# A change to a kernel

A Trainium2 kernel in raw Bass. Each change is traced through the code before it is run; then its result is given, and at the end why.

## The inputs

From the reference program:

~~~python
D_MODEL = 1024
BATCH = 1
SEQ = 256
DEPTH = 2
DEC_BATCH = 8
DEC_SEQ = 1
PAST_LEN = 1024
PAGE_SIZE = 128
BRANCH_W = D_MODEL // 2
HEAD_DIM = 64
ROPE_THETA = 500000.0
EPS = 1e-6
NEG = -1e30
FORCE = 1e9
Q_BLOCK = 128
HG_HEADS = 4
HG_K = BRANCH_W // HG_HEADS
HG_V = BRANCH_W // HG_HEADS
HG_CHUNK = 64
DSA_HEADS = BRANCH_W // HEAD_DIM
DSA_KV_HEADS = 2
IDX_HEADS = 8
IDX_DIM = 64
DSA_TOPK = 256
NSA_HEADS = BRANCH_W // HEAD_DIM
NSA_KV_HEADS = 2
CMP_BLOCK = 32
CMP_STRIDE = 16
CMP_HIDDEN = HEAD_DIM
SEL_BLOCK = 64
SEL_TOPN = 16
WINDOW = 512
DSA_KV_W = DSA_KV_HEADS * HEAD_DIM
NSA_KV_W = NSA_KV_HEADS * HEAD_DIM
IN_SPLITS = (
    HG_HEADS * HG_K, HG_HEADS * HG_K, HG_HEADS * HG_V, BRANCH_W,
    DSA_HEADS * HEAD_DIM, DSA_KV_W, DSA_KV_W, IDX_HEADS * IDX_DIM, IDX_DIM, IDX_HEADS, BRANCH_W,
    NSA_HEADS * HEAD_DIM, NSA_KV_W, NSA_KV_W, NSA_KV_W, NSA_KV_W, NSA_KV_W, NSA_KV_W, NSA_HEADS * 3, BRANCH_W,
    D_MODEL, D_MODEL, D_MODEL,
)
def setup_inputs(seed: int = 0) -> dict:
    key = jax.random.key(seed)
    ks = jax.random.split(key, 20)
    nrm = lambda k, shape, scale: scale * jax.random.normal(k, shape, jnp.float32)
    n_pages = PAST_LEN // PAGE_SIZE
    n_used = DEC_BATCH * n_pages
    n_phys = n_used + (n_used + 3) // 4
    page_table = jax.random.permutation(ks[2], n_phys)[:n_used].reshape(DEC_BATCH, n_pages).astype(jnp.int32)
    wc = min(WINDOW, PAST_LEN)
    return {
        'x_prompt': nrm(ks[0], (BATCH, SEQ, D_MODEL), 1.0),
        'x_sample': nrm(ks[1], (DEC_BATCH, DEC_SEQ, D_MODEL), 1.0),
        'cache_kv': nrm(ks[3], (DEPTH, n_phys, PAGE_SIZE, CACHE_W), 1.0),
        'page_table': page_table,
        'state_win': nrm(ks[4], (DEPTH, DEC_BATCH, wc, WIN_W), 1.0),
        'state_hgrn': nrm(ks[5], (DEPTH, DEC_BATCH, HG_HEADS, HG_K, HG_V), 0.3),
        'norm_g': 1.0 + nrm(ks[6], (DEPTH, D_MODEL), 0.02),
        'w_in': nrm(ks[7], (DEPTH, D_MODEL, IN_COLS), D_MODEL ** -0.5),
        'hgrn_lb_logits': nrm(ks[8], (DEPTH, HG_HEADS * HG_K), 0.5),
        'hgrn_onorm_g': 1.0 + nrm(ks[9], (DEPTH, HG_HEADS * HG_V), 0.02),
        'dsa_qk_norm_g': 1.0 + nrm(ks[10], (DEPTH, 2, HEAD_DIM), 0.02),
        'dsa_idx_k_norm_g': 1.0 + nrm(ks[11], (DEPTH, IDX_DIM), 0.02),
        'nsa_qk_norm_g': 1.0 + nrm(ks[12], (DEPTH, 4, HEAD_DIM), 0.02),
        'nsa_cmp_pe': nrm(ks[13], (DEPTH, 2, CMP_BLOCK, HEAD_DIM), 0.1),
        'nsa_cmp_w1': nrm(ks[14], (DEPTH, 2, CMP_BLOCK * HEAD_DIM, CMP_HIDDEN), (CMP_BLOCK * HEAD_DIM) ** -0.5),
        'nsa_cmp_b1': nrm(ks[15], (DEPTH, 2, CMP_HIDDEN), 0.01),
        'nsa_cmp_w2': nrm(ks[16], (DEPTH, 2, CMP_HIDDEN, HEAD_DIM), CMP_HIDDEN ** -0.5),
        'w_branch': nrm(ks[17], (DEPTH, 3, BRANCH_W, D_MODEL), BRANCH_W ** -0.5),
        'w_out': nrm(ks[18], (DEPTH, D_MODEL, D_MODEL), D_MODEL ** -0.5),
    }
def setup_inputs(seed=0):
    import zlib
    import numpy as np
    out = dict(_drawn_inputs(seed))
    spreads = {}
    factors = {'hgrn_onorm_g': 5.776,
     'dsa_qk_norm_g': 7.088,
     'dsa_idx_k_norm_g': 6.094,
     'nsa_qk_norm_g': 4.405,
     'nsa_cmp_pe': 5.228,
     'nsa_cmp_b1': 43.758}
    for name, (base, spread) in spreads.items():
        noise = np.random.default_rng([zlib.crc32(name.encode()), seed]).standard_normal(out[name].shape)
        drawn = base * np.exp(spread * noise) if base else spread * noise
        out[name] = jnp.asarray(drawn.astype(out[name].dtype))
    for name, factor in factors.items():
        out[name] = (out[name] * factor).astype(out[name].dtype)
    return out
~~~

## The kernel

This version passes the check below. Parts that the changes do not touch are left out, as marked.

~~~python
import numpy as np
import concourse.bass as bass
from concourse import mybir
from contextlib import ExitStack
F32 = mybir.dt.float32
I32 = mybir.dt.int32
ALU = mybir.AluOpType
ACT = mybir.ActivationFunctionType
AXX = mybir.AxisListType.X
D = 1024
LP = 256
NS = 8
# ... lines 13 to 18 left out
HD = 64
# ... lines 20 to 239 left out
def hybrid_step(nc, x_cols, pages_kv, page_table, state_win, win_k, win_v, state_hgrn, weights, small_w, cmp_w1,
                const, gate_rows, y_cols, z_keys, z_vals, p_hgrn, s_win, s_hgrn):
    ctx = ExitStack()
    with ctx:
# ... lines 244 to 320 left out
        AT = at(25472, 3, 4, 128)
# ... lines 322 to 372 left out
        lvl = K("levels").rearrange("p (l t) -> p l t", l=8).bitcast(I32)
        causal = K("causal")
        ps = ctx.enter_context(nc.psum_tensor("ps", [128, 8, 512], F32))
# ... lines 376 to 453 left out
        cosb = lambda n: K("cos").unsqueeze(1).to_broadcast([128, n, LT])
        sinb = lambda n: K("sin").unsqueeze(1).to_broadcast([128, n, LT])
        halves = (slice(0, HD), slice(HD, 128))
        HEADS = (0, 4, 1, 5, 2, 6, 3, 7)
        eight = [slice(32 * h, 32 * h + NS) for h in range(4)]
        all4 = slice(0, 96 + NS)
        quarter = [slice(32 * h, 32 * h + 32) for h in range(4)]
        seq_cols = slice(LP, LT)
# ... lines 462 to 486 left out
        def load_index_keys(engine, l, pair, pages):
            for i in range(NPG):
                for h in range(2):
                    if (2 * pair + h, i) in pages:
                        engine.dma_start(ikT[halves[h], pair, i * PAGE:(i + 1) * PAGE], page_of("index", l, pages[2 * pair + h, i]))\
# ... lines 492 to 512 left out
        def _(sp):
# ... lines 514 to 516 left out
            for l in range(DEPTH):
                l1 = bass.ds(l, 1)
                def send(name):
# ... lines 520 to 523 left out
                    if at_ >= NSLOT:
# ... lines 525 to 527 left out
                        elif old[0] == "m":
# ... lines 529 to 619 left out
        def _(pool):
# ... lines 621 to 625 left out
            for l in range(DEPTH):
# ... lines 627 to 642 left out
                for u, h2 in enumerate(halves):
                    for kv, z in enumerate((Z_NCK, Z_NCV)):
                        for g, h in enumerate(halves):
# ... lines 646 to 685 left out
        def _(pe):
# ... lines 687 to 697 left out
            for l in range(DEPTH):
                def project(name, only=None):
# ... lines 700 to 704 left out
                    for j, job in enumerate(jobs):
# ... lines 706 to 732 left out
                        elif job[0] == "S":
# ... lines 734 to 756 left out
                    last.then_inc(grp_p.sem, grp_p.mark(f"ss {name}"))
                for name in FRONT:
                    if name in SLAB_OF:
                        project(name)
                    else:
                        group(name)
                project("hf0")
                group("ss nq")
                project("hf1")
                project("hq0", 0)
                pe.wait_ge(grp_v.sem, grp_v(l, "zr nq"))
                for t in range(3):
                    n = 128 if t < 2 else NS
                    cols = slice(t * 128, t * 128 + n)
                    for i, z in enumerate((Z_DV, Z_NSV, Z_NWV)):
                        last = nc.tensor.transpose(ps[0:n, 2 + t, 128 * i:128 * i + 128], Z[:, z, cols], ident)
                last.then_inc(rows_p.sem, rows_p.mark("rows"))
                project("hq0", 1)
                pe.wait_ge(rows_a.sem, rows_a(l, "rows"))
                for t in range(2):
                    last = nc.tensor.transpose(ps[:, 2, t * NH:t * NH + NH], Z[0:NH, Z_IW, t * 128:t * 128 + 128], ident[0:NH, 0:NH])
                last.then_inc(pidx_p.sem, pidx_p.mark("iw"))
                def dots(n):
                    if n >= 2:
                        pe.wait_ge(pidx_a.sem, pidx_a(l, f"relu {n - 2}"))
                    h = HEADS[n]
                    r, j, bank = halves[h // 4], h % 4, 4 + n % 2
                    mm(ps[:, bank, 0:128], Z[r, Z_IQ + j, 0:128], Z[r, Z_IK, 0:128], start=True, stop=True)
                    mm(ps[:, bank, 128:384], Z[r, Z_IQ + j, 128:256], Z[r, Z_IK, 0:256], start=True, stop=True)\
                        .then_inc(pidx_p.sem, pidx_p.mark(f"dot {n}"))
                def key_scores(pair):
                    for i in range(2):
                        pe.wait_ge(ik_in[pair][i], (l + 1) * NPG * 16)
                    for i, h2 in enumerate(halves):
                        last = mm(ps[h2, 6, :], QI[:, pair * ROWS:(pair + 1) * ROWS], ikT[:, pair, i * 512:i * 512 + 512],
                                  start=(pair == 0), stop=(pair == 3))
                    last.then_inc(skey_p.sem, skey_p.mark(f"dot {pair}"))
                dots(0)
                dots(1)
                pe.wait_ge(sidx_v.sem, sidx_v(l, "iwd"))
                iwd = iwD.rearrange("p s h -> p (s h)")
                mm(ps[0:NS, 3, 0:64], ones[0:NS, 0:NS], iwd, start=True, stop=True)
                mm(ps[0:NS, 3, 64:128], Z[0:HD, Z_IK, seq_cols], QF[0:HD, 0, :], start=True, stop=True)
                for h2 in halves:
                    last = mm(ps[h2, 6, 0:NS], iwd, ones[0:NS, 0:NS], start=True, stop=True)
                last.then_inc(sidx_p.sem, sidx_p.mark("iwb"))
                pe.wait_ge(pidx_a.sem, pidx_a(l, "iw"))
                pe.wait_ge(sidx_a.sem, sidx_a(l, "new"))
                dots(2)
                dots(3)
                project("hq1", 0)
                dots(4)
                dots(5)
                pe.wait_ge(sidx_v.sem, sidx_v(l, "iws"))
                key_scores(0)
                dots(6)
                dots(7)
                project("hq1", 1)
                pe.wait_ge(pidx_a.sem, pidx_a(l, f"relu {NH - 1}"))
                key_scores(1)
                project("hi0")
                key_scores(2)
                project("hi1", 0)
                key_scores(3)
                project("hi1", 1)
                gates = iter(GATE_JOBS)
                mixes = iter(range(NMIX))
                def arrived(name):
                    slot, use, dmas = SLOT_AT[name]
                    pe.wait_ge(slab_in[slot], (l * SLOT_DMAS[slot] + dmas) * 16)
                    return slab_view(name)
                def mix(bank, after=None):
                    n = next(mixes)
                    if after is not None:
                        pe.wait_ge(mx_a.sem, mx_a(l, f"m {after}"))
                    a, d = n // KD, n % KD
                    v = arrived(f"m{a}{d // 2}")
                    for k in range(KD):
                        last = mm(ps[:, bank, 0:LT], v[:, k, (d % 2) * 128:(d % 2) * 128 + 128], hT[:, k, :], start=(k == 0), stop=(k == KD - 1))
                    last.then_inc(mx_p.sem, mx_p.mark(f"m {n}"))
# ... lines 837 to 842 stand in the diff
                        last = mm(ps[:, 2 + t, h * 128:h * 128 + 128], kT[:, h, t * 128:t * 128 + 128], Zq[:, h, t * 128:t * 128 + 128], start=True, stop=True)
                last.then_inc(hg_p.sem, hg_p.mark("a diag"))
                pe.wait_ge(sidx_a.sem, sidx_a(l, "relu"))
                for q in range(4):
                    h2 = halves[q // 2]
                    last = mm(ps[eight[q], 7, 0:NQ], iwS[h2], RI[h2, (q % 2) * NQ:(q % 2) * NQ + NQ], start=True, stop=True)
                last.then_inc(sidx_p.sem, sidx_p.mark("flat"))
                for i in range(8):
                    pe.wait_ge(hg_v.sem, hg_v(l, f"m {i}"))
                    b = 4 if i % 2 == 0 else 2
                    m = M_[:, i % 2, :].rearrange("p (h t) -> p h t", h=4)
                    if i < 7:
                        if i:
# ... lines 856 to 863 stand in the diff
                    last.then_inc(hg_p.sem, hg_p.mark(f"a {i}"))
                    project(*next(gates))
                project(*next(gates))
                pe.wait_ge(hg_v.sem, hg_v(l, "a 6"))
                pe.wait_ge(sidx_v.sem, sidx_v(l, "flat"))
                pe.wait_ge(hg_a.sem, hg_a(l, "far"))
                pe.wait_ge(proj_free, l * NJOB + JOB_AT["hi1", 0] + 4)
                for h in range(4):
                    c = slice(h * 128, h * 128 + 128)
                    mm(ps[:, 6, c], HV[:, 0, c], AT[:, 0, h, :], start=True, stop=True)
                    mm(ps[:, 7, c], HV[:, 0, c], AT[:, 2, h, :], start=True, stop=False)
                    last = mm(ps[:, 7, c], HV[:, 1, c], AT[:, 1, h, :], start=False, stop=True)
                last.then_inc(hg_p.sem, hg_p.mark("o"))
                project(*next(gates))
                pe.wait_ge(hg_v.sem, hg_v(l, "m 8"))
                kf = M_[:, 0, :].rearrange("p (h t) -> p h t", h=4)
                for t in range(2):
                    for h in range(4):
                        last = nc.tensor.transpose(ps[:, 2 + t, h * 128:h * 128 + 128], kf[:, h, t * 128:t * 128 + 128], ident)
                last.then_inc(hg_p.sem, hg_p.mark("kfT"))
                for h in range(4):
                    last = mm(ps[eight[h], 5, 0:128], kT[:, h, seq_cols], ident, start=True, stop=True)
                last.then_inc(hg_p.sem, hg_p.mark("kd"))
                project(*next(gates))
                pe.wait_ge(hg_a.sem, hg_a(l, "kfT"))
                kft = M_[:, 1, :].rearrange("p (t c) -> p t c", t=2)
                for h in range(4):
                    c = slice(h * 128, h * 128 + 128)
                    mm(ps[:, 4, c], kft[:, 0, c], HV[:, 0, c], start=True, stop=False)
                    last = mm(ps[:, 4, c], kft[:, 1, c], HV[:, 1, c], start=False, stop=True)
                last.then_inc(hg_p.sem, hg_p.mark("sfin"))
                for h in range(4):
                    last = mm(ps[eight[h], 2, 0:NS], Zq[:, h, seq_cols], kT[:, h, seq_cols], start=True, stop=True)
                last.then_inc(hg_p.sem, hg_p.mark("qk"))
                project(*next(gates))
                pe.wait_ge(S_in, l * 16 + 16)
                pe.wait_ge(hg_v.sem, hg_v(l, "dqk"))
                pe.wait_ge(hg_a.sem, hg_a(l, "kd"))
                for s in range(NS):
                    for h in range(4):
                        mm(ps[eight[h], 5, 128:256], FQ[:, h, s * NS:(s + 1) * NS], S[:, s, h, :], start=(s == 0), stop=False)
                for h in range(4):
                    last = mm(ps[eight[h], 5, 128:256], dqk[eight[h], :], HVs[eight[h], :], start=False, stop=True)
                last.then_inc(hg_p.sem, hg_p.mark("od"))
                def outer(i):
                    for h in range(4):
                        last = mm(ps[:, (2, 3, 6, 7)[h], :], HK[eight[h], :], VD[eight[h], 4 * i:4 * i + 4, :], start=True, stop=True)
                    last.then_inc(hg_p.sem, hg_p.mark(f"kv {i}"))
                pe.wait_ge(hg_v.sem, hg_v(l, "vd"))
                outer(0)
                pe.wait_ge(hg_a.sem, hg_a(l, "od"))
                nc.tensor.transpose(ps[:, 4, all4], od[all4], ident[all4, all4]).then_inc(hg_p.sem, hg_p.mark("odT"))
                mix(0)
                pe.wait_ge(hg_v.sem, hg_v(l, "sn 0"))
                outer(1)
                pe.wait_ge(hg_a.sem, hg_a(l, "sq"))
                for i in range(3):
                    last = mm(ps[:, (4, 5, 1)[i], 0:352], ones, HSQ[:, i * 352:(i + 1) * 352], start=True, stop=True)
                last.then_inc(hg_p.sem, hg_p.mark("ss"))
                def scores(a, t):
                    _, zq, zk = attn[a]
                    for j in range(4):
                        for g, r in enumerate(halves):
                            q = Z[r, zq + j, t * 128:t * 128 + 128]
                            if t == 0:
                                last = mm(ps[:, g, j * 128:j * 128 + 128], q, Z[r, zk, 0:128], start=True, stop=True)
                            else:
                                last = mm(ps[:, 2 + 2 * g + j // 2, (j % 2) * 256:(j % 2) * 256 + 256], q, Z[r, zk, 0:256], start=True, stop=True)
                    last.then_inc(at_p.sem, at_p.mark(f"s {a}{t}"))
                pe.wait_ge(hg_a.sem, hg_a(l, "ln ss"))
                mixed(0)
                scores(0, 0)
                pe.wait_ge(hg_v.sem, hg_v(l, "sn 1"))
                scores(0, 1)
                mix(6)
                mix(7)
                mix(6, after=1)
                for a in range(3):
                    for t in range(2):
                        for g in range(2):
# ... lines 944 to 951 left out
                    for t in range(2):
# ... lines 953 to 959 left out
                        for kb in range(t + 1):
                            for g, r in enumerate(halves):
# ... lines 962 to 981 left out
                for t in range(2):
                    for h in (0, 4, 1, 5, 2, 6, 3, 7):
                        r, j = halves[h // 4], h % 4
# ... lines 985 to 997 left out
                for t in range(2):
                    for g, r in enumerate(halves):
# ... lines 1000 to 1005 left out
                for c in range(3):
                    if c:
                        pe.wait_ge(cp_v.sem, cp_v(l, f"gb {c - 1}"))
                    for j in range(4):
                        r = slice(32 * j, 32 * j + 24)
# ... lines 1011 to 1062 left out
                for a, (h, c) in enumerate(((halves[0], 0), (halves[1], 0), (halves[0], NS))):
# ... lines 1064 to 1081 left out
                mm(ps[halves[1], 3, 0:NSEL], PTc[0:NCS, :], K("cover", NCS), start=True, stop=True).then_inc(dc_p.sem, dc_p.mark("imp"))
# ... lines 1083 to 1086 left out
                mm(ps[halves[1], 3, 0:NSEL], K("group_sum")[halves[1], :], dr[halves[1], 0:NSEL], start=True, stop=True)\
# ... lines 1088 to 1152 left out
        def _(act):
# ... lines 1154 to 1162 left out
            for l in range(DEPTH):
# ... lines 1164 to 1178 left out
                def evacuate(name, only=None):
                    for j, job in enumerate(SLAB_OF[name][2]):
# ... lines 1181 to 1194 left out
                        if name == "ikw":
                            b, i, _ = SQUARES[Z_IK]
                            for h in halves:
# ... lines 1198 to 1223 left out
                for name in FRONT[2:]:
                    if name in SLAB_OF:
                        evacuate(name)
                    elif name[:2] == "ss":
# ... lines 1228 to 1281 left out
                copy(AT[:, 2, :, :], ps[:, 6, :].rearrange("p (h t) -> p h t", h=4)).then_inc(hg_a.sem, hg_a.mark("far"))
# ... lines 1283 to 1297 left out
                silu_gates(slice(0, 2))
# ... lines 1299 to 1324 left out
                for a in range(3):
                    for t, g in GH:
# ... lines 1327 to 1329 left out
                        elif t:
# ... lines 1331 to 1340 left out
                silu_gates(slice(2, 3))
# ... lines 1342 to 1362 left out
                for g, r in enumerate(halves):
# ... lines 1364 to 1369 left out
                def shift(p):
                    act.wait_ge(pg_p.sem, pg_p(l, f"u {2 * p + 1}"))
                    lo, hi = halves
# ... lines 1373 to 1392 left out
                for th in range(2):
                    copy(SW[0:ROWS, 256 * th:256 * th + 256], ps[halves[th], 2, 0:256], SCALE)
# ... lines 1395 to 1429 left out
        def _(ve):
# ... lines 1431 to 1454 left out
            def lower_bounds():
# ... lines 1456 to 1459 left out
                TT(lbl[:, 0:DEPTH, :], logits, st[:, 0:4].unsqueeze(1).to_broadcast([128, DEPTH, 4]), ALU.subtract).then_inc(lb_v, 1)
# ... lines 1461 to 1465 left out
                TT(lbl[:, 0:DEPTH, :], lbl[:, 0:DEPTH, :], st[:, 4:8].unsqueeze(1).to_broadcast([128, DEPTH, 4]), ALU.mult)
# ... lines 1467 to 1473 left out
            for l in range(DEPTH):
# ... lines 1475 to 1507 left out
                for g, h in enumerate(halves):
                    hh = slice(4 * g, 4 * g + 4)
# ... lines 1510 to 1520 left out
                TT(iwD, Z[0:NH, Z_IW, seq_cols].unsqueeze(2).to_broadcast([NH, NS, NH]), i8.unsqueeze(1).to_broadcast([NH, NS, NH]), ALU.mult)\
                    .then_inc(sidx_v.sem, sidx_v.mark("iwd"))
                ve.memset(QI, 0.0)
                ve.drain()
                qi = QI.rearrange("p (a x) -> p a x", a=4)
                for u, h2 in enumerate(halves):
                    for g, h in enumerate(halves):
                        TC(qi[h2, :, u * NH + 4 * g:u * NH + 4 * g + 4], Z[h, Z_IQ:Z_IQ + 4, LP + u:LT:2].rearrange("p j a -> p a j"))
                ve.wait_ge(sidx_p.sem, sidx_p(l, "iwb"))
                STT(iwS, ps[:, 6, 0:NS], IW_SCALE, K("own_s"), ALU.mult, ALU.mult)
                ve.drain().then_inc(sidx_v.sem, sidx_v.mark("iws"))
                for n, h in enumerate(HEADS):
                    ve.wait_ge(pidx_a.sem, pidx_a(l, f"relu {n}"))
                    for t, c in enumerate((slice(0, 128), slice(128, 384))):
                        STT(acc[:, c], RL[:, n % 2, c], iwP[:, t, h:h + 1], causal[:, c] if n == 0 else acc[:, c], ALU.mult, ALU.add)
                    ve.drain().then_inc(pidx_v.sem, pidx_v.mark(f"acc {n}"))
                def top_keys(c):
                    for _ in range(TOPK_P // 8):
                        nc.vector.max(top8[:, :], acc[:, c])
                        ve.drain()
                        nc.vector.match_replace(acc[:, c], top8[:, :], acc[:, c], taken)
                        ve.drain()
                ve.wait_ge(sidx_a.sem, sidx_a(l, "new"))
                TT(i2, i2, iwB[0:NS, :], ALU.mult)
                ve.drain()
                TT(i2, i2, K("seq_rows", NS), ALU.mult)
                ve.drain()
                ve.memset(scores_in[0:96, NQ:NQ + 1], taken)
                RED(scores_in[eight[3], NQ:NQ + 1], i2, AXX, ALU.add)
                ve.drain().then_inc(sidx_v.sem, sidx_v.mark("new"))
                top_keys(slice(0, 128))
                ve.wait_ge(hg_a.sem, hg_a(l, "gates"))
                for h in range(4):
                    TS(kT[:, h, :], kT[:, h, :], lb1[:, h:h + 1], None, ALU.mult)
                    TS(fT[:, h, :], fT[:, h, :], lb1[:, h:h + 1], lb[:, h:h + 1], ALU.mult, ALU.add)
                ve.memset(AT[:, 0:2, :, :], 0.0)
                ve.drain().then_inc(hg_v.sem, hg_v.mark("f"))
                top_keys(slice(128, 384))
                TS(msk, acc, taken, NEG, ALU.not_equal, ALU.mult)
                ve.drain()
                TT(msk, msk, causal, ALU.add)
                ve.drain().then_inc(pidx_v.sem, pidx_v.mark("mask"))
                ve.wait_ge(hg_a.sem, hg_a(l, "ln"))
                for h in range(4):
                    nc.vector.tensor_tensor_scan(cb[:, h, :], K("chunk_reset"), D_[:, h, :], 0.0, ALU.mult, ALU.add)
                ve.drain()
                DE = (E_, D_)
                q, k = Z[:, Z_HQ:Z_HQ + 4, 0:LP], kT[:, :, 0:LP]
                tot = cb.rearrange("p h (c t) -> p h c t", c=4)[:, :, :, 63]
                def decays(i):
                    d = DE[i % 2]
                    if i <= 6:
                        w = 1 << i
                        b = cb.rearrange("p h t -> p (h t)").rearrange("p (n z w) -> p n z w", z=2, w=w)
                        o = d.rearrange("p h t -> p (h t)").rearrange("p (n z w) -> p n z w", z=2, w=w)
                        mid = b[:, :, 0, w - 1:w].to_broadcast([128, 1024 // (2 * w), w])
                        TT(o[:, :, 0, :], mid, b[:, :, 0, :], ALU.subtract)
                        if i < 6:
                            TT(o[:, :, 1, :], b[:, :, 1, :], mid, ALU.subtract)
                        else:
                            TC(o[:, :, 1, :], b[:, :, 1, :])
                    else:
                        b = cb.rearrange("p h (c t) -> p h c t", c=4)
                        o = d.rearrange("p h (c t) -> p h c t", c=4)
                        T = lambda c: tot[:, :, c:c + 1].to_broadcast([128, 4, 64])
                        m = 4 if i == 8 else 2
                        TT(o[:, :, 0:m, :], tot[:, :, 0:m].unsqueeze(3).to_broadcast([128, 4, m, 64]), b[:, :, 0:m, :], ALU.subtract)
                        if i == 7:
                            TC(o[:, :, 2, :], b[:, :, 2, :])
                            TT(o[:, :, 3, :], b[:, :, 3, :], T(2), ALU.add)
                            ve.drain()
                            TT(o[:, :, 0, :], o[:, :, 0, :], T(1), ALU.add)
                        else:
                            TT(st[:, 0:4], tot[:, :, 3], tot[:, :, 2], ALU.add)
                            ve.drain()
                            TT(st[:, 4:8], st[:, 0:4], tot[:, :, 1], ALU.add)
                            TT(o[:, :, 2, :], o[:, :, 2, :], T(3), ALU.add)
                            TT(o[:, :, 1, :], o[:, :, 1, :], st[:, 0:4].unsqueeze(2).to_broadcast([128, 4, 64]), ALU.add)
                            ve.drain()
                            TT(o[:, :, 0, :], o[:, :, 0, :], st[:, 4:8].unsqueeze(2).to_broadcast([128, 4, 64]), ALU.add)
                    ve.drain().then_inc(hg_v.sem, hg_v.mark(f"d {i}"))
                def merge(i, banks, level):
                    ve.wait_ge(hg_p.sem, hg_p(l, "a diag" if i < 0 else f"a {i}"))
                    rest()
                    for t in range(2):
                        nc.vector.copy_predicated(AT[:, t, :, :], lvl[:, level:level + 1, :].to_broadcast([128, 4, 128]),
                                                  ps[:, banks + t, :].rearrange("p (h t) -> p h t", h=4))
                    ve.drain().then_inc(hg_v.sem, hg_v.mark("a diag" if i < 0 else f"a {i}"))
                def left_out(rounds):
                    for n in rounds:
                        x = unsorted if n else scores_in
                        nc.vector.max(sorted_[all4, 8 * n:8 * n + 8], x[all4])
                        ve.drain()
                        if n < TOPK_S // 8 - 1:
                            nc.vector.match_replace(unsorted[all4], sorted_[all4, 8 * n:8 * n + 8], x[all4], taken)
                            ve.drain()
                def best_of_pairs():
                    for a in (0, 2):
                        TC(pairs_[eight[a]], sorted_[eight[a + 1]])
                    ve.drain()
                    for a, best in ((0, ALU.max), (2, ALU.min)):
                        STT(sorted_[eight[a]], pairs_[eight[a]], -1.0, sorted_[eight[a]], ALU.mult, best)
                    ve.drain()
                def sort_pairs():
                    r, x, o = slice(0, 64 + NS), sorted_, pairs_
                    d = NQ // 2
                    while d:
                        xs, os = (v[r].rearrange("p (n z d) -> p n z d", z=2, d=d) for v in (x, o))
                        TT(os[:, :, 0, :], xs[:, :, 0, :], xs[:, :, 1, :], ALU.max)
                        TT(os[:, :, 1, :], xs[:, :, 0, :], xs[:, :, 1, :], ALU.min)
                        ve.drain()
                        x, o, d = o, x, d // 2
                def threshold():
                    one = eight[0]
                    TC(pairs_[one], sorted_[eight[2]])
                    for q in (1, 2):
                        ve.memset(scores_in[quarter[q], NQ:NQ + 1], -taken)
                    ve.drain()
                    STT(pairs_[one], pairs_[one], -1.0, sorted_[one], ALU.mult, ALU.max)
                    ve.drain()
                    RED(tkv[one, 0:1], pairs_[one], AXX, ALU.min)
                    ve.drain()
                    for q in range(1, 4):
                        TC(tkv[eight[q], 0:1], tkv[one, 0:1])
                    ve.drain()
                def compared(step):
                    if step == 0:
                        TS(dropped[all4], scores_in[all4], sgn[all4], tkv[all4, 0:1], ALU.mult, ALU.is_lt)
                    if step == 1:
                        TS(equal[all4], scores_in[all4], sgn[all4], tkv[all4, 0:1], ALU.mult, ALU.is_equal)
                    if step == 2:
                        ve.drain()
                        RED(tkv[all4, 2:3], dropped[all4], AXX, ALU.add)
                    if step == 3:
                        ve.drain()
                        RED(tkv[all4, 3:4], equal[all4], AXX, ALU.add)
                def limits(step):
                    one, counts = eight[0], tkv[0:NS, 4:12].rearrange("p (k q) -> p q k", q=4)
                    ve.drain()
                    if step == 0:
                        for q in range(4):
                            TC(counts[:, q, :], tkv[eight[q], 2:4])
                    if step == 1:
                        RED(tkv[one, 1:2], tkv[one, 4:12], AXX, ALU.add)
                    if step == 2:
                        TS(tkv[one, 1:2], tkv[one, 1:2], float(TOPK_S - 4 * (NQ + 1)), None, ALU.add)
                    if 3 <= step <= 5:
                        q = step - 2
                        TT(tkv[one, 3 + q:4 + q], tkv[one, q if q == 1 else 2 + q:q + 1 if q == 1 else 3 + q], tkv[one, 7 + q:8 + q], ALU.subtract)
                    if step == 6:
                        for q in range(1, 4):
                            TC(tkv[eight[q], 1:2], tkv[one, 3 + q:4 + q])
                def dropped_ties(step):
                    ve.drain()
                    if step == 0:
                        nc.vector.tensor_tensor_scan(rank[all4], ones[all4, 0:1].to_broadcast([96 + NS, NQ + 1]), equal[all4], 0.0, ALU.mult, ALU.add)
                    if step == 1:
                        STT(equal[all4], rank[all4], tkv[all4, 1:2], equal[all4], ALU.is_gt, ALU.mult)
                    if step == 2:
                        TT(dropped[all4], dropped[all4], equal[all4], ALU.add)
                        ve.drain().then_inc(sidx_v.sem, sidx_v.mark("left out"))
                decays(0)
                for i in range(9):
                    if i < 8:
                        decays(i + 1)
                    if 2 <= i <= 5:
                        left_out([i - 2])
                    ve.wait_ge(hg_a.sem, hg_a(l, f"e {i}"))
                    m = M_[:, i % 2, :].rearrange("p (h t) -> p h t", h=4)
                    if i == 8:
# ... lines 1691 to 1702 left out
                    elif i <= 7:
# ... lines 1704 to 1708 left out
                TT(VD[all4], HVs[all4].unsqueeze(1).to_broadcast([96 + NS, NS, 128]),
                   K("own_32")[all4].unsqueeze(2).to_broadcast([96 + NS, NS, 128]), ALU.mult).then_inc(hg_v.sem, hg_v.mark("vd"))
# ... lines 1711 to 1734 left out
                def out_of_psum(a, t):
                    ve.wait_ge(at_p.sem, at_p(l, f"o {a}{t}"))
                    o, c = ps[:, 6 + t, :].rearrange("p (j t) -> p j t", j=4), slice(t * 128, t * 128 + 128)
                    last = TT(Y[:, 1, :, c], o, Y[:, 1, :, c], ALU.mult) if a == 0 else TC(OC[:, a, :, c], o)
                    last.then_inc(at_v.sem, at_v.mark(f"ev {a}{t}"))
                def normalised(a):
                    for t, g in GH:
# ... lines 1742 to 1746 left out
                        TT(x, x, st[:, 16 + c:20 + c].unsqueeze(2).to_broadcast([128, 4, n]), ALU.mult)
# ... lines 1748 to 1773 left out
                for t in range(2):
                    for g in range(2):
                        STT(SC[:, t, 4 * g:4 * g + 4], ps[:, 4 + 2 * g + t, 0:4 * NCP].rearrange("p (h c) -> p h c", h=4), SCALE,
                            K("cmp_add")[:, t * NCP:(t + 1) * NCP].unsqueeze(1).to_broadcast([128, 4, NCP]), ALU.mult, ALU.add)
# ... lines 1778 to 1781 left out
                TT(scb, scb, st[:, 0:16].unsqueeze(2).to_broadcast([128, 16, NCP]), ALU.subtract).then_inc(cp_v.sem, cp_v.mark("s"))
# ... lines 1783 to 1787 left out
                TT(scb, scb, st[:, 32:48].unsqueeze(2).to_broadcast([128, 16, NCP]), ALU.mult)
                ve.drain()
                TT(SC, SC, K("cmp_mul").rearrange("p (t c) -> p t c", t=2).unsqueeze(2).to_broadcast([128, 2, NH, NCP]), ALU.mult)\
# ... lines 1791 to 1799 left out
                for g, r in enumerate(halves):
# ... lines 1801 to 1815 left out
                def join(p):
                    ve.wait_ge(dc_a.sem, dc_a(l, f"hb {p}"))
                    x = ps[:, 6 + p % 2, :].rearrange("p (x n g) -> p x n g", x=4, g=2)
                    lo, hi = halves
# ... lines 1820 to 1862 left out
                lo = halves[1]
# ... lines 1864 to 1880 left out
                STT(x, dr[lo, 0:NSEL - 1].unsqueeze(2).to_broadcast([ROWS, NSEL - 1, SB]), NEG, x, ALU.mult, ALU.add)
# ... lines 1882 to 1904 left out
                for gg, r in enumerate(halves):
# ... lines 1906 to 1988 left out
~~~

## The check

Each version is built for the chip and then run in the instruction-level simulator with its race detector on. The run must end, and the outputs must be finite and agree with the reference within bounds. A version can fail by a data race, a semaphore race, a deadlock, NaN or inf, wrong values, a read of memory that it has not written, or a refusal by the build. The simulator fills memory that was never written with NaN and refuses most reads of bytes that still belong to an earlier tile. The race detector takes semaphore waits and drains, with what follows from them, as order. Queue order serves between TensorE's matmuls and transposes, except in the row-tile case below; on another engine it does not order a compute instruction's write after an earlier compute instruction's read, whatever the distance. It also counts as data races, when nothing orders them, two engines on one PSUM bank and 32-partition quadrant, reads included; two matmuls from different row tiles of one tiling mode into one bank and quadrant; and two Pool instructions in which different Q7 cores both read or both write the same 16 partitions, the cores being counted from each operand's start partition. A wait on an engine's compute instruction covers its earlier compute instructions. Most reads of SBUF or PSUM bytes last written under another tensor's name are refused, padding included.

## Change 1, to the kernel above

~~~diff
--- before.py
+++ after.py
@@ -837,6 +837,12 @@
                 def mixed(n):
                     pe.wait_ge(mx_a.sem, mx_a(l, f"m {n}"))
                 Zq = Z[:, Z_HQ:Z_HQ + 4, :]
+                def level_blocks(i):
+                    if i < 5:
+                        return [(h, h) for h in halves]
+                    if i == 5:
+                        return [(slice(r, r + 32), slice(r + 32, r + 64)) for r in (0, 64)]
+                    return [(halves[0], halves[1])]
                 pe.wait_ge(hg_v.sem, hg_v(l, "f"))
                 for t in range(2):
                     for h in range(4):
@@ -856,8 +862,10 @@
                             pe.wait_ge(hg_v.sem, hg_v(l, f"a {i - 2}" if i >= 2 else "a diag"))
                         for t in range(2):
                             for h in range(4):
-                                x = m[:, h, t * 128:t * 128 + 128]
-                                last = mm(ps[:, b + t, h * 128:h * 128 + 128], x, x, start=True, stop=True)
+                                for s, q in level_blocks(i):
+                                    x = m[:, h, t * 128 + s.start:t * 128 + s.stop]
+                                    y = m[:, h, t * 128 + q.start:t * 128 + q.stop]
+                                    last = mm(ps[s, b + t, h * 128 + q.start:h * 128 + q.stop], x, y, start=True, stop=True)
                     else:
                         for h in range(4):
                             last = mm(ps[:, 6, h * 128:h * 128 + 128], m[:, h, 0:128], m[:, h, 128:256], start=True, stop=True)
~~~

### Trace

1. The diff, hunk by hunk.
 - Hunk 1 adds `level_blocks(i)`: i<5 gives (0:64, 0:64) and (64:128, 64:128); i=5 gives (0:32, 32:64) and (64:96, 96:128); i=6 gives (0:64, 64:128).
 - Hunk 2 replaces each 128×128 product in banks `b + t` (4,5 for even i, 2,3 for odd i) by one or two smaller products into `ps[s, b + t, h * 128 + q...]`. No semaphore, wait or increment changes. The names `s`, `q`, `y` are bound in the loop.

2. Do the blocks hold every element that the merge needs? `decays(i)` uses w = 1<<i and pairs the first w positions of each 2w group with the second w. At i=0 groups are 2 wide and at i=4 they are 32 wide, all inside a 64-wide half. At i=5 the sources are 0:32 and 64:96, the targets 32:64 and 96:128. At i=6 the source is 0:64 and the target 64:128. These are exactly the listed blocks, provided that the `levels` mask has the same structure, which its use per level indicates.

3. Is the orientation right? `AT` is the moving operand of `mm(ps[:, 6, c], HV[:, 0, c], AT[:, 0, h, :]...)`, so its partitions are source positions. The matmul computes `lhsT.T @ rhs`, so `x` (slice s) sets the output partitions and `y` (slice q) the columns. Source on partitions and target on columns agree.

4. Operand legality. x is 128 partitions by 64 or 32 columns, y the same. Outputs start at partition 0 or 64, with 64 or 32 partitions, and stay within one bank: the largest column end is 3*128+128 = 512. The widths match: at i=5, 32 by 32; at i=6, 64 by 64.

5. Can two of these matmuls collide in a bank? Every one contracts over all 128 partitions, so no two use different row tiles. The outputs at partitions 0 and 64 are different column tiles on different quadrants, which the Trainium skill's PSUM page allows in one bank. TensorE order serves for the rest.

6. Does `start=True` harm a neighbour? It clears written-bits over a bank and the written quadrants, not data. Each product here is a single start/stop matmul, so no open sum is lost.

7. Semaphores: `last` after the loops is the final block of h=3, t=1, and `last.then_inc(hg_p.sem, hg_p.mark(f"a {i}"))` still fires once per level. Matmuls complete in program order, so it covers all of them. Reuse of banks is still held by `a {i - 2}` or `a diag`: i=1 waits for `a diag` (banks 2,3), i=2 for `a 0`, i=6 for `a 4`.

8. What does the merge read? `copy_predicated` takes all of `ps[:, banks + t, :]`, 128×512, while the level now writes only some. At i=1, 3, 5 banks 2,3 are full from the diagonal products, which cover four times 128 columns. At i=5 the unwritten partitions 32:64 and 96:128 hold older finite values. All are under the name `ps`, so no foreign tensor is read.

9. Banks 4,5 at i=0 of layer 0 are harder. Earlier printed writers are `dots`, columns 0:128 and 128:384 on all partitions, and the rows transposes, columns 0:384. Off-diagonal parts of columns 384:512 (partitions 0:64 at 448:512, partitions 64:128 at 384:448) have no printed writer. The lines of `project` and `group` and the kernel's start are left out, so whether they cover it is undecided.

10. If those bytes were NaN, would they reach a result? The mask is zero there at levels 0, 2 and 4, and at level 6 columns 448:512 on partitions 0:64 are written before being selected. `copy_predicated` leaves `AT` unchanged where the mask is zero, and `ve.memset(AT[:, 0:2, :, :], 0.0)` supplies the zeros. Nothing non-finite enters `AT`; only a refusal of the masked read itself could fail.

11. Rebound names: `q` was already a loop name, and `s` is set again by `for s in range(NS)` before its use. The comprehensions inside `level_blocks` keep their own names.

12. Weighing: masks, orientation, tiles and semaphores hold. The riskiest access is the first merge's read of bank 4,5 columns 384:512, closed in value by the predicate and the `AT` memset, though a refusal as unwritten stays possible. The forecast is a narrow pass, with an unwritten read as the alternative.

Verdict before the run: it passes the check (chance of passing: 56 in 100).

### Result

The version read memory that it had not written, or went out of bounds.

~~~text
RuntimeError: Attempt to read data for psum tensor ps (id: 1) accessed memory that's partially uninitialized
~~~

## Trying a fix

Step 9 names it: psum tensor ps (id: 1) is likely partially uninitialized in banks 4 and 5, columns 384:512, at merge 0. Merge 0 reads 128 by 512, so level 0 must write whole squares once; banks 2 and 3 already get them from "a diag".

~~~diff
--- before.py
+++ after.py
@@ -839,4 +839,6 @@
                 Zq = Z[:, Z_HQ:Z_HQ + 4, :]
                 def level_blocks(i):
+                    if i == 0:
+                        return [(slice(0, 128), slice(0, 128))]
                     if i < 5:
                         return [(h, h) for h in halves]
~~~

Level 0 now writes four 128-column squares over all partitions of banks 4 and 5, so merges 0, 2, 4 and 6 read only written bytes; levels 1 to 6 keep their smaller blocks. Waits and marks are unchanged, and the level 0 products are those of the passing kernel. What remains is a mask of another shape than the blocks, or a left-out reader; both look unlikely, so a pass is expected. Chance of passing: 90 in 100.

The patched version passed the check.

The run confirms that the bytes left unwritten at level 0 were the refused ones; it was not run on a chip. The patch cures the fault and gives up the block cut at i=0 alone, which is eight whole products again. The try's "level 0 must write whole squares once" is too strong: `merge` could instead read just the written blocks. "Likely" covered the left-out writers. The calls of `merge`, which give the banks, are left out too; that level 0 is read from banks 4 and 5 is inferred from `b` and the wait on `a {i}`, and the passing run fits it.

## Why change 1 failed

The rule is the check's: most reads of never-written memory are refused, here even where a predicate discards the value. Before the change the eight 128×128 products of level 0 filled both banks before the first `merge` read them, so no earlier writer was needed, and levels 2, 4 and 6 found them full. On a chip the zero mask should drop the stale corners from `AT`, so likely the checker alone objects; not run.

The trace in hindsight. Step 12 and the verdict went wrong. Step 9 reached the right place, "Off-diagonal parts of columns 384:512", then called coverage "undecided". It also lists the `rows` transposes as writers of banks 4 and 5, though `ps[0:n, 2 + t, ...]` reaches only bank 4 of the two, and there only `NS` partitions. Step 10 turned to whether NaN could enter `AT`, and step 12 let "closed in value by the predicate and the `AT` memset" outweigh the refusal.

The printed code gave the strong sign: `dots` ends at column 384, and `start=True` products write just their own block. An unseen writer of precisely those corners was given enough weight for a narrow pass.

Steps 2, 3, 5 and 7, on block geometry, orientation, tiles and waits, hold, and the patched version keeps the smaller blocks of levels 1 to 6 and passes. Step 8's full banks 2 and 3 explain why odd levels were safe. The trace named no second fault.

To carry over. When a matmul is cut down to the blocks that a mask will select, check that the masked reader is cut down too, or that every other byte it reads in that bank has an earlier writer. A zero predicate protects the result but does not excuse the read under this check.
